# Extra 64-wide tiled matmuls ahead of the full product in the level loop of the chunk inverse (tensor engine)

A Trainium2 kernel in raw Bass, reviewed for correctness before it was run.

## The reference

~~~python
import math
import jax, jax.numpy as jnp
from jax import lax
import numpy as np
D_MODEL = 1024
BATCH = 1
SEQ = 256
DEPTH = 2
N_EVEN = (DEPTH + 1) // 2
N_ODD = DEPTH // 2
RMS_EPS = 1e-6
DA_HEADS = 4
DA_HEAD_DIM = 64
DA_V_DIM = 2 * DA_HEAD_DIM
DA_QK_WIDTH = 2 * DA_HEADS * DA_HEAD_DIM
DA_V_WIDTH = DA_HEADS * DA_V_DIM
Q_BLOCK = 128
ROPE_THETA = 500000.0
ROT_DIM = DA_HEAD_DIM // 4
SUBLN_EPS = 1e-5
SC_WIDTH = 512
SC_GROUPS = 8
SC_KERNEL = 3
EVEN_IN_WIDTH = 2 * DA_QK_WIDTH + DA_V_WIDTH + 3 * SC_WIDTH
EVEN_MIX_WIDTH = DA_V_WIDTH + SC_WIDTH
DN_HEADS = 8
DN_HEAD_DIM = 128
DN_WIDTH = DN_HEADS * DN_HEAD_DIM
DN_CONV = 4
DN_CHUNK = 64
ODD_IN_WIDTH = 4 * DN_WIDTH + 2 * DN_HEADS
D_FF = 3584
N_EXPERTS = 8
TOP_K = 2
EXPERT_D_FF = 3584
MOE_BLOCK = 256
PLE_DIM = 256
kernel_name = "hybrid_diffattn_shortconv_gdn_moe_trunk"
def rmsnorm(x, g, eps=RMS_EPS):
    xf = x.astype(jnp.float32)
    y = xf * lax.rsqrt(jnp.mean(xf * xf, axis=-1, keepdims=True) + eps)
    return (y * g.astype(jnp.float32)).astype(x.dtype)
def split_cols(t, widths):
    idx = np.cumsum(widths)[:-1].tolist()
    return jnp.split(t, idx, axis=-1)
def causal_dwconv(u, w):
    K = w.shape[0]
    S = u.shape[1]
    up = jnp.pad(u, ((0, 0), (K - 1, 0), (0, 0)))
    out = up[:, 0:S] * w[0]
    for j in range(1, K):
        out = out + up[:, j:j + S] * w[j]
    return out
def partial_rotary(x, positions):
    inv_freq = ROPE_THETA ** (-jnp.arange(0, ROT_DIM, 2, dtype=jnp.float32) / ROT_DIM)
    ang = positions.astype(jnp.float32)[..., None] * inv_freq
    cos = jnp.cos(ang)[:, :, None, :]
    sin = jnp.sin(ang)[:, :, None, :]
    xr = x[..., :ROT_DIM].astype(jnp.float32)
    x1, x2 = xr[..., :ROT_DIM // 2], xr[..., ROT_DIM // 2:]
    rot = jnp.concatenate([x1 * cos - x2 * sin, x2 * cos + x1 * sin], axis=-1).astype(x.dtype)
    return jnp.concatenate([rot, x[..., ROT_DIM:]], axis=-1)
def lambda_init(layer_idx):
    return 0.8 - 0.6 * math.exp(-0.3 * layer_idx)
def diff_attention(q, k, v, lam, positions):
    Bsz, H2, S, dh = q.shape
    H = H2 // 2
    nqb = S // Q_BLOCK
    qf = (q.astype(jnp.float32) * (dh ** -0.5)).reshape(Bsz, H2, nqb, Q_BLOCK, dh).transpose(2, 0, 1, 3, 4)
    qpos = positions.reshape(Bsz, nqb, Q_BLOCK).transpose(1, 0, 2)
    kf = k.astype(jnp.float32)
    vf = v.astype(jnp.float32)
    def block(args):
        qb, pq = args
        s = jnp.einsum('bhqd,bhkd->bhqk', qb, kf)
        mask = positions[:, None, None, :] <= pq[:, None, :, None]
        s = jnp.where(mask, s, -jnp.inf)
        pm = jax.nn.softmax(s, axis=-1).reshape(Bsz, H, 2, Q_BLOCK, S)
        a = pm[:, :, 0] - lam * pm[:, :, 1]
        return jnp.einsum('bhqk,bhkv->bhqv', a, vf)
    out = lax.map(block, (qf, qpos))
    return out.transpose(1, 2, 0, 3, 4).reshape(Bsz, H, S, 2 * dh)
def even_mixer(hn, positions, w_in, w_out, lam_q1, lam_k1, lam_q2, lam_k2, subln_g, conv_w, layer_idx):
    Bsz, S, _ = hn.shape
    proj = hn @ w_in
    q, k, v, b_gate, c_gate, xb = split_cols(
        proj, [DA_QK_WIDTH, DA_QK_WIDTH, DA_V_WIDTH, SC_WIDTH, SC_WIDTH, SC_WIDTH])
    q = partial_rotary(q.reshape(Bsz, S, 2 * DA_HEADS, DA_HEAD_DIM), positions)
    k = partial_rotary(k.reshape(Bsz, S, 2 * DA_HEADS, DA_HEAD_DIM), positions)
    v = v.reshape(Bsz, S, DA_HEADS, DA_V_DIM)
    lam_0 = lambda_init(layer_idx)
    f32 = jnp.float32
    lam = (jnp.exp(jnp.sum(lam_q1.astype(f32) * lam_k1.astype(f32)))
           - jnp.exp(jnp.sum(lam_q2.astype(f32) * lam_k2.astype(f32))) + lam_0)
    o = diff_attention(q.transpose(0, 2, 1, 3), k.transpose(0, 2, 1, 3), v.transpose(0, 2, 1, 3), lam, positions)
    o = rmsnorm(o, subln_g, SUBLN_EPS) * (1.0 - lam_0)
    o = o.transpose(0, 2, 1, 3).reshape(Bsz, S, DA_V_WIDTH).astype(hn.dtype)
    sc = b_gate * causal_dwconv(c_gate * xb, conv_w)
    return jnp.concatenate([o, sc], axis=-1) @ w_out
def l2norm(x, eps=1e-6):
    return x * lax.rsqrt(jnp.sum(x * x, axis=-1, keepdims=True) + eps)
def chunk_gated_delta_rule(q, k, v, g, beta):
    Bsz, S, H, dk = q.shape
    dv = v.shape[-1]
    C = DN_CHUNK
    N = S // C
    def chunks(t):
        t = jnp.moveaxis(t, 2, 1)
        return t.reshape(t.shape[:2] + (N, C) + t.shape[3:])
    q = chunks(q * (dk ** -0.5))
    k = chunks(k)
    v = chunks(v)
    g = jnp.cumsum(chunks(g), axis=-1)
    beta = chunks(beta)
    k_beta = k * beta[..., None]
    v_beta = v * beta[..., None]
    incl = jnp.tril(jnp.ones((C, C), dtype=bool))
    strict = jnp.tril(jnp.ones((C, C), dtype=bool), -1)
    gdiff = g[..., :, None] - g[..., None, :]
    decay = jnp.where(incl, jnp.exp(jnp.where(incl, gdiff, 0.0)), 0.0)
    L = jnp.where(strict, jnp.einsum('bhnid,bhnjd->bhnij', k_beta, k) * decay, 0.0)
    T = L + jnp.eye(C, dtype=jnp.float32)
    u = lax.linalg.triangular_solve(T, v_beta, left_side=True, lower=True, unit_diagonal=True)
    w = lax.linalg.triangular_solve(T, k_beta * jnp.exp(g)[..., None], left_side=True, lower=True,
                                    unit_diagonal=True)
    a_intra = jnp.einsum('bhnid,bhnjd->bhnij', q, k) * decay
    def step(state, xs):
        qi, ki, ui, wi, gi, ai = xs
        v_new = ui - jnp.einsum('bhcd,bhdv->bhcv', wi, state)
        o = (jnp.einsum('bhcd,bhdv->bhcv', qi * jnp.exp(gi)[..., None], state)
             + jnp.einsum('bhij,bhjv->bhiv', ai, v_new))
        g_last = gi[..., -1:]
        state = (state * jnp.exp(g_last)[..., None]
                 + jnp.einsum('bhcd,bhcv->bhdv', ki * jnp.exp(g_last - gi)[..., None], v_new))
        return state, o
    xs = tuple(jnp.moveaxis(t, 2, 0) for t in (q, k, u, w, g, a_intra))
    state0 = jnp.zeros((Bsz, H, dk, dv), jnp.float32)
    _, o = lax.scan(step, state0, xs)
    o = jnp.moveaxis(o, 0, 2).reshape(Bsz, H, S, dv)
    return jnp.moveaxis(o, 1, 2)
def odd_mixer(hn, w_in, conv_w, a_log, dt_bias, onorm_g, w_out):
    Bsz, S, _ = hn.shape
    f32 = jnp.float32
    proj = hn @ w_in
    qkv, z, b, a = split_cols(proj, [3 * DN_WIDTH, DN_WIDTH, DN_HEADS, DN_HEADS])
    qkv = jax.nn.silu(causal_dwconv(qkv, conv_w))
    q, k, v = jnp.split(qkv.astype(f32), 3, axis=-1)
    q = l2norm(q.reshape(Bsz, S, DN_HEADS, DN_HEAD_DIM))
    k = l2norm(k.reshape(Bsz, S, DN_HEADS, DN_HEAD_DIM))
    v = v.reshape(Bsz, S, DN_HEADS, DN_HEAD_DIM)
    beta = jax.nn.sigmoid(b.astype(f32))
    g = -jnp.exp(a_log.astype(f32)) * jax.nn.softplus(a.astype(f32) + dt_bias.astype(f32))
    o = chunk_gated_delta_rule(q, k, v, g, beta)
    o = rmsnorm(o, onorm_g) * jax.nn.silu(z.astype(f32).reshape(Bsz, S, DN_HEADS, DN_HEAD_DIM))
    return o.reshape(Bsz, S, DN_WIDTH).astype(hn.dtype) @ w_out
def swiglu(xn, w1, w3, w2):
    return (jax.nn.silu(xn @ w1) * (xn @ w3)) @ w2
def moe_swiglu(xn, w_router, w1, w3, w2):
    Bsz, S, D = xn.shape
    T = Bsz * S
    xt = xn.reshape(T, D)
    logits = (xt @ w_router).astype(jnp.float32)
    top_logit, top_idx = lax.top_k(logits, TOP_K)
    gates = jax.nn.softmax(top_logit, axis=-1).astype(xn.dtype)
    n_assign = T * TOP_K
    e_flat = top_idx.reshape(-1).astype(jnp.int32)
    tok_flat = jnp.repeat(jnp.arange(T, dtype=jnp.int32), TOP_K)
    g_flat = gates.reshape(-1)
    order = jnp.argsort(e_flat)
    e_sorted = e_flat[order]
    counts = jnp.zeros((N_EXPERTS,), jnp.int32).at[e_flat].add(1)
    starts = jnp.cumsum(counts) - counts
    padded = ((counts + MOE_BLOCK - 1) // MOE_BLOCK) * MOE_BLOCK
    pends = jnp.cumsum(padded)
    pstarts = pends - padded
    dest = pstarts[e_sorted] + (jnp.arange(n_assign, dtype=jnp.int32) - starts[e_sorted])
    P = ((n_assign + MOE_BLOCK - 1) // MOE_BLOCK) * MOE_BLOCK + N_EXPERTS * MOE_BLOCK
    NB = P // MOE_BLOCK
    buf_tok = jnp.full((P,), T, jnp.int32).at[dest].set(tok_flat[order])
    buf_gate = jnp.zeros((P,), xn.dtype).at[dest].set(g_flat[order])
    blk_e = jnp.minimum(
        jnp.searchsorted(pends, jnp.arange(NB, dtype=jnp.int32) * MOE_BLOCK, side='right'), N_EXPERTS - 1)
    x_pad = jnp.concatenate([xt, jnp.zeros((1, D), xt.dtype)], axis=0)
    def run_block(args):
        tok, gate, e = args
        xb = x_pad[tok]
        hb = jax.nn.silu(xb @ w1[e]) * (xb @ w3[e])
        return (hb @ w2[e]) * gate[:, None]
    y = lax.map(run_block, (buf_tok.reshape(NB, MOE_BLOCK), buf_gate.reshape(NB, MOE_BLOCK), blk_e))
    out = jnp.zeros((T + 1, D), xn.dtype).at[buf_tok].add(y.reshape(P, D))
    return out[:T].reshape(Bsz, S, D)
def setup_inputs(seed: int = 0) -> dict:
    key = jax.random.key(seed)
    ks = jax.random.split(key, 32)
    f32 = jnp.float32
    def nrm(k, shape, fan_in):
        return jax.random.normal(k, shape, f32) * (fan_in ** -0.5)
    def gain(k, shape):
        return 1.0 + 0.05 * jax.random.normal(k, shape, f32)
    x = jax.random.normal(ks[0], (BATCH, SEQ, D_MODEL), f32)
    p = jax.random.normal(ks[1], (DEPTH, BATCH, SEQ, PLE_DIM), f32)
    positions = jnp.tile(jnp.arange(SEQ, dtype=jnp.int32)[None, :], (BATCH, 1))
    ln_mix = gain(ks[2], (DEPTH, D_MODEL))
    ln_ffn = gain(ks[3], (DEPTH, D_MODEL))
    ln_ple = gain(ks[4], (DEPTH, D_MODEL))
    ln_final = gain(ks[5], (D_MODEL,))
    w_in_even = nrm(ks[6], (N_EVEN, D_MODEL, EVEN_IN_WIDTH), D_MODEL)
    w_out_even = nrm(ks[7], (N_EVEN, EVEN_MIX_WIDTH, D_MODEL), EVEN_MIX_WIDTH)
    lam_q1 = 0.1 * jax.random.normal(ks[8], (N_EVEN, DA_HEAD_DIM), f32)
    lam_k1 = 0.1 * jax.random.normal(ks[9], (N_EVEN, DA_HEAD_DIM), f32)
    lam_q2 = 0.1 * jax.random.normal(ks[10], (N_EVEN, DA_HEAD_DIM), f32)
    lam_k2 = 0.1 * jax.random.normal(ks[11], (N_EVEN, DA_HEAD_DIM), f32)
    subln_gain = gain(ks[12], (N_EVEN, DA_V_DIM))
    conv_w_short = nrm(ks[13], (N_EVEN, SC_KERNEL, SC_WIDTH), SC_KERNEL)
    w_in_odd = nrm(ks[14], (N_ODD, D_MODEL, ODD_IN_WIDTH), D_MODEL)
    conv_w_qkv = nrm(ks[15], (N_ODD, DN_CONV, 3 * DN_WIDTH), DN_CONV)
    a_log = jnp.log(jax.random.uniform(ks[16], (N_ODD, DN_HEADS), f32, 1.0, 16.0))
    dt = jnp.exp(jax.random.uniform(ks[17], (N_ODD, DN_HEADS), f32, math.log(1e-3), math.log(1e-1)))
    dt_bias = dt + jnp.log(-jnp.expm1(-dt))
    onorm_gain = gain(ks[18], (N_ODD, DN_HEAD_DIM))
    w_out_odd = nrm(ks[19], (N_ODD, DN_WIDTH, D_MODEL), DN_WIDTH)
    w1_dense = nrm(ks[20], (N_EVEN, D_MODEL, D_FF), D_MODEL)
    w3_dense = nrm(ks[21], (N_EVEN, D_MODEL, D_FF), D_MODEL)
    w2_dense = nrm(ks[22], (N_EVEN, D_FF, D_MODEL), D_FF)
    w_router = nrm(ks[23], (N_ODD, D_MODEL, N_EXPERTS), D_MODEL)
    w1_moe = nrm(ks[24], (N_ODD, N_EXPERTS, D_MODEL, EXPERT_D_FF), D_MODEL)
    w3_moe = nrm(ks[25], (N_ODD, N_EXPERTS, D_MODEL, EXPERT_D_FF), D_MODEL)
    w2_moe = nrm(ks[26], (N_ODD, N_EXPERTS, EXPERT_D_FF, D_MODEL), EXPERT_D_FF)
    w_ple_gate = nrm(ks[27], (DEPTH, D_MODEL, D_MODEL), D_MODEL)
    w_ple_proj = nrm(ks[28], (DEPTH, PLE_DIM, D_MODEL), PLE_DIM)
    return {"x": x, "p": p, "positions": positions, "ln_mix": ln_mix, "ln_ffn": ln_ffn,
            "ln_ple": ln_ple, "ln_final": ln_final, "w_in_even": w_in_even, "w_out_even": w_out_even,
            "lam_q1": lam_q1, "lam_k1": lam_k1, "lam_q2": lam_q2, "lam_k2": lam_k2,
            "subln_gain": subln_gain, "conv_w_short": conv_w_short, "w_in_odd": w_in_odd,
            "conv_w_qkv": conv_w_qkv, "a_log": a_log, "dt_bias": dt_bias, "onorm_gain": onorm_gain,
            "w_out_odd": w_out_odd, "w1_dense": w1_dense, "w3_dense": w3_dense, "w2_dense": w2_dense,
            "w_router": w_router, "w1_moe": w1_moe, "w3_moe": w3_moe, "w2_moe": w2_moe,
            "w_ple_gate": w_ple_gate, "w_ple_proj": w_ple_proj}
def reference(x, p, positions, ln_mix, ln_ffn, ln_ple, ln_final, w_in_even, w_out_even,
              lam_q1, lam_k1, lam_q2, lam_k2, subln_gain, conv_w_short, w_in_odd, conv_w_qkv,
              a_log, dt_bias, onorm_gain, w_out_odd, w1_dense, w3_dense, w2_dense,
              w_router, w1_moe, w3_moe, w2_moe, w_ple_gate, w_ple_proj):
    h = x
    for i in range(DEPTH):
        j = i // 2
        hn = rmsnorm(h, ln_mix[i])
        if i % 2 == 0:
            h = h + even_mixer(hn, positions, w_in_even[j], w_out_even[j], lam_q1[j], lam_k1[j],
                               lam_q2[j], lam_k2[j], subln_gain[j], conv_w_short[j], i)
            hn = rmsnorm(h, ln_ffn[i])
            h = h + swiglu(hn, w1_dense[j], w3_dense[j], w2_dense[j])
        else:
            h = h + odd_mixer(hn, w_in_odd[j], conv_w_qkv[j], a_log[j], dt_bias[j], onorm_gain[j],
                              w_out_odd[j])
            hn = rmsnorm(h, ln_ffn[i])
            h = h + moe_swiglu(hn, w_router[j], w1_moe[j], w3_moe[j], w2_moe[j])
        gate = jax.nn.sigmoid(rmsnorm(h, ln_ple[i]) @ w_ple_gate[i])
        h = h + gate * (p[i] @ w_ple_proj[i])
    return rmsnorm(h, ln_final)
_drawn_inputs = setup_inputs
def setup_inputs(seed=0):
    import zlib
    import numpy as np
    out = dict(_drawn_inputs(seed))
    spreads = {}
    factors = {'ln_ple': 3.069, 'lam_k1': 5.814, 'lam_q2': 5.902}
    for name, (base, spread) in spreads.items():
        noise = np.random.default_rng([zlib.crc32(name.encode()), seed]).standard_normal(out[name].shape)
        drawn = base * np.exp(spread * noise) if base else spread * noise
        out[name] = __import__('jax').numpy.asarray(drawn.astype(out[name].dtype))
    for name, factor in factors.items():
        out[name] = (out[name] * factor).astype(out[name].dtype)
    return out
~~~

## The kernel before

This version passed the check below.

Parts that the change does not touch are left out, as marked.

~~~python
import math
from contextlib import ExitStack
import numpy as np
import concourse.bass as bass
from concourse import mybir
F32 = mybir.dt.float32
F32R = mybir.dt.float32r
I32 = mybir.dt.int32
ALU = mybir.AluOpType
ACT = mybir.ActivationFunctionType
AX = mybir.AxisListType.X
P = 128
SEQ = 256
D = 1024
NT = SEQ // P
KC = D // P
RMS_EPS = 1e-6
SUBLN_EPS = 1e-5
L2_EPS = 1e-6
HEADS_A = 4
DH = 64
ROT = 16
HALF_ROT = ROT // 2
ROPE_THETA = 500000.0
LAM0 = 0.8 - 0.6 * math.exp(0.0)
SC_TAPS = 3
DN_TAPS = 4
HEADS_D = 8
QKV_CHUNKS = 3 * HEADS_D
FF = 3584
FJ = FF // 512
NE = 8
MAX_OVER = 3
HALF_FJ = 2 * FJ
PIECE = 2048
RAW = 6
SPLIT = 3
PER_BLOCK = 6 * FJ
STEPS = 2 * FJ
PER_PAIR = 2 * PER_BLOCK
PLAIN = NE // 2 - 1
PLE = 256
NEG = -1.0e30
TWO_PI = (6.28125, 0.0019350051879882812, 2 * math.pi - 6.28125 - 0.0019350051879882812)
ROWS_IN = 16 * 7
SMALL_IN = 16 * 11
LEVELS = 7
C_ID, C_UP, C_ONE, C_IOTA, C_LEV = 0, 128, 256, 384, 512
C_FREQ = C_LEV + LEVELS * 128
C_EID = C_FREQ + HALF_ROT
C_LOW = C_EID + NE
C_S8 = C_LOW + NE * NE
C_S16 = C_S8 + NE
C_W = C_S16 + 2 * HEADS_D
P_QKV_E = 0
P_CONV_E = P_QKV_E + 6
P_OUT_E = P_CONV_E + 6
P_MLP = P_OUT_E + 4
P_PROJ_E = P_MLP + 3 * HALF_FJ
P_GATE_E = P_PROJ_E + 1
P_QKV_O = P_GATE_E + 4
P_Z = P_QKV_O + 12
P_OUT_O = P_Z + 4
P_PROJ_O = P_OUT_O + 4
P_MOE = P_PROJ_O + 1
# ... lines 66 to 91 left out
MLP_ORDER = up_down_order(HALF_FJ)
MLP_AT = {key: P_MLP + i for i, key in enumerate(MLP_ORDER)}
MOE_ORDER = [(m, s, part) for m, s in up_down_order(STEPS) for part in range(2)]
MOE_AT = {key: i for i, key in enumerate(MOE_ORDER)}
# ... lines 96 to 110 left out
def trunk(nc, a, out):
    ctx = ExitStack()
    with ctx:
        def sb(name, shape, dt=F32):
            return ctx.enter_context(nc.sbuf_tensor(name, shape, dt))
        def sem(name):
            return ctx.enter_context(nc.semaphore(name))
# ... lines 118 to 120 left out
        with ExitStack() as place:
            x_both = place.enter_context(nc.sbuf_tensor("x_both", [P, 2 * KC * SEQ], F32R))
# ... lines 123 to 171 left out
        NBC = NE + MAX_OVER + 3
        ps = ctx.enter_context(nc.psum_tensor("ps", [P, 8, 512], F32))
# ... lines 174 to 185 left out
        class Area:
            def __init__(self, name):
                self.name, self.n, self.held = name, 0, ExitStack()
            def take(self, *dims, dt=F32):
                self.n += 1
                size = int(np.prod(dims))
                v = self.held.enter_context(nc.sbuf_tensor(f"{self.name}{self.n}", [P, size], dt))[:, :]
# ... lines 193 to 199 left out
        G_MIX, G_FFN, G_PLE, G_SUB, G_ON, G_CW = 0, 16, 32, 48, 49, 50
        GAIN_AT = [G_MIX, G_FFN, G_PLE, G_MIX + KC, G_FFN + KC, G_PLE + KC]
# ... lines 202 to 207 left out
        PADS = SC_TAPS - 1 + SEQ
# ... lines 209 to 225 left out
        with ExitStack() as place:
            rx_both = place.enter_context(nc.sbuf_tensor("rx_both", [P, 2 * KC * SEQ], F32R))
# ... lines 228 to 273 left out
        PADW = DN_TAPS - 1 + SEQ
# ... lines 275 to 278 left out
        LT = and_in(ar.take(HEADS_D, P), second_hi, 0, "p (h s) -> p h s", h=HEADS_D)
        X = and_in(ar.take(HEADS_D, P), second_hi, 1024, "p (h s) -> p h s", h=HEADS_D)
        XT = ar.take(NT, HEADS_D, P)
        bt = and_in(ar.take(2, 4, P), second_lo, 0, "p (g c s) -> p g c s", g=2, c=4)
        pm = and_in(ar.take(2, 4, P), second_lo, 1024, "p (g c s) -> p g c s", g=2, c=4)
        S1 = ar.take(HEADS_D, P)
# ... lines 285 to 290 left out
        AT = qkvT[:, 16:24, :].rearrange("p a b -> p (a b)").rearrange("p (t h d) -> p t h d", **by_tok)
        odq = ktok
        un = [b.rearrange("p a b c -> p (a b) c") for b in bt]
        qgT = pm[1].rearrange("p a b c -> p (a b) c")
        nwT, kbe, zs = LT[1], X, hn
# ... lines 296 to 350 left out
        H_AT = {1: (3, 4), 2: (6, 8), 3: (11, 12), 4: (15, 16), 6: (19, 20)}
        H_MOE = (3, 4)
        N_BANKS = ((0, 1, 2, 3), (4, 5, 6, 7), (4, 5, 6, 7), (4, 5, 6, 7), (0, 1, 2, 3), (0, 1, 4, 5))
        G_FIRST, G_OWN = (0, 2, 1, 3), (0, 1, 4, 5)
        GATE_BANK = ((2, 3), (6, 7))
        G_BANK = (0, 1, 6, 7)
        CONV_BANK = (2, 6, 7, 6, 7, 6)
# ... lines 358 to 456 left out
        def _(pe):
# ... lines 458 to 586 left out
            mix_out(1, 1)
            pe.wait_ge(o_nrm, 1)
            for b in range(2):
                for hd in (2 * b, 2 * b + 1):
                    for t in range(NT):
                        at = (hd % 2) * SEQ + t * P
                        last = pe.transpose(ps[:, 4 + b, at:at + P], oat[:, t, hd, :], ident)
                last.then_inc(oT_ps, 1)
            pe.wait_ge(mix_lo, 2)
            mix_out(0, 0)
            mix_out(1, 0)
            norm_x(1)
            def turn_p(i, bank):
                pe.wait_ge(p_in, 16 + 32 * i)
                for c in range(2):
                    for t in range(NT):
                        last = pe.transpose(ps[:, bank, c * SEQ + t * P:c * SEQ + (t + 1) * P],
                                            p_tok[:, t, c * P:(c + 1) * P], ident)
                last.then_inc(pT_ps, 1)
            def hidden(m, s, norm=None):
                n = MLP_AT[m, s]
                split_wait(n)
                if s >= 1:
                    pe.wait_ge(gate_sum if m == 0 else up_sum, s)
                wh, wl = split_of(n, SEQ)
                for c in range(2):
                    for k in range(KC):
                        if c == 0:
                            first(norm, k)
                        pe.matmul(ps[:, 2 * m + c, :], wh[:, k, c * P:(c + 1) * P],
                                  x_both[:, k * 2 * SEQ:(k + 1) * 2 * SEQ], start=(k == 0), stop=False)
                        last = pe.matmul(ps[:, 2 * m + c, 0:SEQ], wl[:, k, c * P:(c + 1) * P], xs_hi[:, k, :],
                                         start=False, stop=(k == KC - 1))
                last.then_inc(piece_used, 1)
            hidden(0, 0, norm=1)
            hidden(1, 0)
            for s in range(HALF_FJ):
                if s + 1 < HALF_FJ:
                    hidden(0, s + 1)
                    hidden(1, s + 1)
                n = MLP_AT[2, s]
                split_wait(n)
                pe.wait_ge(gated_lo, s + 1)
                if s == HALF_FJ - 1:
                    turn_p(0, 1)
                wh, wl = split_of(n, D)
                for c in range(2):
                    for t in range(NT):
                        at = c * SEQ + t * P
                        for half in range(2):
                            cut = slice(half * 512, (half + 1) * 512)
                            last = product(ps[:, 4 + 2 * t + half, :],
                                           (g_hi[:, s % 2, at:at + P], g_lo[:, s % 2, at:at + P]),
                                           (wh[:, c, cut], wl[:, c, cut]),
                                           s == 0 and c == 0, s == HALF_FJ - 1 and c == 1)
                last.then_inc(piece_used, 1)
            def proj(n, c, j, t, bank):
                wh, wl = split_of(n, D)
                tok, cut = slice(t * P, (t + 1) * P), slice(j * 512, (j + 1) * 512)
                return product(ps[:, bank, :], (p_hi[:, c, tok], p_lo[:, c, tok]), (wh[:, c, cut], wl[:, c, cut]),
                               c == 0, c == 1)
            pe.wait_ge(pT_lo, 1)
            split_wait(P_PROJ_E)
            for c in range(2):
                for j in range(2):
                    for t in range(NT):
                        last = proj(P_PROJ_E, c, j, t, 2 * j + t)
            last.then_inc(piece_used, 1)
            norm_x(2)
            pe.wait_ge(n_lo, KC * 2 + 2)
            for j in range(2):
                for half in range(2):
                    n = P_GATE_E + 2 * j + half
                    split_wait(n)
                    tokens_out((4 + 2 * j, 5 + 2 * j), (xs_hi, xs_lo), n, half, norm=2 if j == 0 else None)
            norm_x(3)
            pe.wait_ge(small_lo, 2)
            def small_product(norm, bank, x, ws, width, done):
                for k in range(KC):
                    first(norm, k)
                    last = pe.matmul(ps[0:width, bank, :], ws[:, k, :], x[:, k * 2 * SEQ:(k + 1) * 2 * SEQ],
                                     start=(k == 0), stop=(k == KC - 1))
                last.then_inc(done, 1)
            def small_turn(i, bank, width, at_sum, done):
                cols = width // 2
                for t in range(NT):
                    for u in range(2):
                        last = pe.matmul(ps[:, bank, t * cols:(t + 1) * cols],
                                         small_t[i][0:width, u * SEQ + t * P:u * SEQ + (t + 1) * P],
                                         con[0:width, at_sum:at_sum + cols], start=(u == 0), stop=(u == 1))
                last.then_inc(done, 1)
            small_product(3, 3, x_both, wba_s, 4 * HEADS_D, small_ps)
            def l2_sum(g):
                pe.wait_ge(l2_sq, g + 1)
                squares = bt[0][:, g % 2].rearrange("p a b -> p (a b)")
                for c in range(2):
                    for t in range(NT):
                        at = t * 8 + (2 * g + c) % 8
                        last = pe.matmul(ps[:, 4 + g // 4, at:at + 1], squares[:, c * SEQ + t * P:c * SEQ + (t + 1) * P],
                                         ones[:, 0:1], start=True, stop=True)
                last.then_inc(l2_ps, 1)
            def l2_spread(i):
                pe.wait_ge(l2_fac, i + 1)
                for g in range(4 * i, 4 * i + 4):
                    if g >= 4:
                        pe.wait_ge(l2_done, g - 3)
                    for c in range(2):
                        for t in range(NT):
                            hd = (2 * g + c) % 8
                            last = pe.matmul(ps[:, g % 4, c * SEQ + t * P:c * SEQ + (t + 1) * P],
                                             l2f[:, i, t, hd:hd + 1].broadcast_to([P, P]), ident, start=True, stop=True)
                    last.then_inc(l2_bc, 1)
            for n in range(12):
                split_wait(P_QKV_O + n)
                if n >= 4:
                    pe.wait_ge(q_pad, n - 3)
                channels_out(n % 4, P_QKV_O + n)
                if n == 0:
                    pe.wait_ge(small_sb, 1)
                    small_turn(0, 7, 4 * HEADS_D, C_S16, smallT_ps)
                if n == 5:
                    pe.wait_ge(g_rdy, 1)
                    for t in range(NT):
                        pe.matmul(ps[:, 7, t * 16:t * 16 + 8], upper, gdec[:, t, :], start=True, stop=True)
                        last = pe.matmul(ps[:, 7, t * 16 + 8:t * 16 + 16], ones, gdec[:, t, :], start=True, stop=True)
                    last.then_inc(cum_ps, 1)
                if 6 <= n < 10:
                    l2_sum(n - 6)
                if n >= 10:
                    l2_sum(2 * n - 16)
                    l2_sum(2 * n - 15)
            pe.wait_ge(q_pad, 12)
            l2_spread(0)
            pe.wait_ge(l2_sd, 2)
            both_tokens_out((4, 5), P_Z)
            l2_spread(1)
            pe.wait_ge(cum_sb, 1)
            both_tokens_out((6, 7), P_Z + 2)
            pe.wait_ge(cv_silu, 6)
            pe.wait_ge(l2_done, 8)
            for t in range(NT):
                if t == 1:
                    pe.wait_ge(z_sb, 4)
                for b in (2, 3, 0, 1):
                    for c in range(4):
                        hd = 4 * b + c
                        last = pe.transpose(ps[:, 4 * t + b, c * P:(c + 1) * P],
                                            qkvT[:, 8 + hd, t * P:(t + 1) * P], ident)
                    last.then_inc(kv_ps, 1)
            def head_cols(bank, c):
                return ps[:, bank, c * P:(c + 1) * P]
            for t in range(NT):
                tok = slice(t * P, (t + 1) * P)
                u = 2 * t
                if t == 0:
                    pe.wait_ge(k_sb, 4)
                    pe.wait_ge(vb_sb, 4)
                for g in range(2):
                    if t == 1:
                        pe.wait_ge(dd_rdy, g + 1)
                    for c in range(4):
                        last = pe.matmul(head_cols(g, c), gdec[:, t, 4 * g + c:4 * g + c + 1].broadcast_to([P, P]),
                                         upper, start=True, stop=True)
                    last.then_inc(rc_ps, 1)
                    if t == 1:
                        pe.wait_ge(kb_rdy, g + 1)
                    for c in range(4):
                        last = pe.matmul(head_cols(2 + g, c), beta[:, t, 4 * g + c:4 * g + c + 1].broadcast_to([P, P]),
                                         ident, start=True, stop=True)
                    last.then_inc(br_ps, 1)
                for g in range(2):
                    if t == 1:
                        pe.wait_ge(at_sb, g + 1)
                    for c in range(4):
                        last = pe.matmul(head_cols(6 + g, c), kT[:, 4 * g + c, tok], qT[:, 4 * g + c, tok],
                                         start=True, stop=True)
                    last.then_inc(at_ps, 1)
                for g in range(2):
                    if t == 1:
                        pe.wait_ge(lt_sb, g + 1)
                    pe.wait_ge(kb_rdy, u + g + 1)
                    for c in range(4):
                        last = pe.matmul(head_cols(4 + g, c), kT[:, 4 * g + c, tok], pm[t][:, g, c, :],
                                         start=True, stop=True)
                    last.then_inc(lt_ps, 1)
            for t in range(NT):
                for g in range(2):
                    pe.wait_ge(x1_rdy, 2 * t + g + 1)
                    pe.wait_ge(dd_rdy if t == 0 else kb_rdy, 2 + g + 1)
                    for c in range(4):
                        last = pe.transpose(head_cols(2 * t + g, c), XT[:, t, 4 * g + c, :], ident)
                    last.then_inc(x1_ps, 1)
            for l in range(1, LEVELS):
                for t in range(NT):
                    for g in range(2):
                        pe.wait_ge(bt_rdy, at_level(l + 1, t, g))
                        if l == 1:
                            pe.wait_ge(x1_sb, 2 * t + g + 1)
                        else:
                            pe.wait_ge(x_sb, at_level(l - 1, t, g))
                        for c in range(4):
                            last = pe.matmul(head_cols(2 * t + g, c), bt[t][:, g, c, :], X[t][:, 4 * g + c, :],
                                             start=True, stop=True)
                        last.then_inc(p_ps, 1)
                for t in range(NT):
                    for g in range(2):
                        if l == 1 and t == 0:
                            pe.wait_ge(at_sb, 2 + g + 1)
                            pe.wait_ge(lt_sb, 2 + g + 1)
                        else:
                            pe.wait_ge(x_sb, at_level(l, t, g) - 2)
                        pe.wait_ge(p_sb, at_level(l, t, g))
                        for c in range(4):
                            last = pe.matmul(head_cols(6 + g, c), pm[t][:, g, c, :], XT[:, t, 4 * g + c, :],
                                             start=True, stop=True)
                        if l < LEVELS - 1:
                            for c in range(4):
                                last = pe.matmul(head_cols(4 + g, c), XT[:, t, 4 * g + c, :], pm[t][:, g, c, :],
                                                 start=True, stop=True)
                        last.then_inc(x_ps, 1)
            for g in range(2):
                pe.wait_ge(x_sb, at_level(LEVELS - 1, 0, g))
                for c in range(4):
                    last = pe.matmul(head_cols(g, c), XT[:, 0, 4 * g + c, :], vb[:, 0, 4 * g + c, :],
                                     start=True, stop=True)
                last.then_inc(u_ps, 1)
            pe.wait_ge(ksc_rdy, 2)
            for g in range(2):
                pe.wait_ge(x_sb, at_level(LEVELS - 1, 1, g))
                for c in range(4):
                    last = pe.matmul(head_cols(6 + g, c), kbe[1][:, 4 * g + c, :], XT[:, 1, 4 * g + c, :],
                                     start=True, stop=True)
                last.then_inc(w_ps, 1)
            for g in range(2):
                pe.wait_ge(u_sb, g + 1)
                for c in range(4):
                    last = pe.matmul(head_cols(4 + g, c), kbe[0][:, 4 * g + c, :], un[0][:, 4 * g + c, :],
                                     start=True, stop=True)
                last.then_inc(s_ps, 1)
            for g in range(2):
                for c in range(4):
                    last = pe.matmul(head_cols(2 + g, c), AT[:, 0, 4 * g + c, :], un[0][:, 4 * g + c, :],
                                     start=True, stop=True)
                last.then_inc(od_ps, 1)
            for g in range(2):
                for c in range(4):
                    last = pe.matmul(head_cols(g, c), gdec[:, 1, 4 * g + c:4 * g + c + 1].broadcast_to([P, P]),
                                     upper, start=True, stop=True)
                last.then_inc(qg_ps, 1)
            for g in range(2):
                pe.wait_ge(w_sb, g + 1)
                pe.wait_ge(s_sb, g + 1)
                for c in range(4):
                    hd = 4 * g + c
                    pe.matmul(head_cols(6 + g, c), XT[:, 1, hd, :], vb[:, 1, hd, :], start=True, stop=False)
                    last = pe.matmul(head_cols(6 + g, c), nwT[:, hd, :], S1[:, hd, :], start=False, stop=True)
                last.then_inc(u_ps, 1)
            for g in range(2):
                pe.wait_ge(u_sb, 2 + g + 1)
                pe.wait_ge(qg_rdy, g + 1)
                for c in range(4):
                    hd = 4 * g + c
                    pe.matmul(head_cols(4 + g, c), qgT[:, hd, :], S1[:, hd, :], start=True, stop=False)
                    last = pe.matmul(head_cols(4 + g, c), AT[:, 1, hd, :], un[1][:, hd, :], start=False, stop=True)
                last.then_inc(od_ps, 1)
            for t in range(NT):
                pe.wait_ge(od_nrm, t + 1)
                for hd in range(HEADS_D):
                    at = (hd % 2) * SEQ + t * P
                    last = pe.transpose(ps[:, hd // 2, at:at + P], AT[:, t, hd, :], ident)
                    if t == NT - 1 and hd % 2:
                        last.then_inc(odT_ps, 1)
            pe.wait_ge(odT_lo, 4)
            both_tokens_out((4, 5), P_OUT_O)
            turn_p(1, 3)
            split_wait(P_OUT_O + 2)
            tokens_out((6, 7), (xs_hi, xs_lo), P_OUT_O + 2, 0)
            pe.wait_ge(h_ready, H_AT[4][0] - 1)
            turn_h(4, 0)
            split_wait(P_OUT_O + 3)
            tokens_out((6, 7), (xs_hi, xs_lo), P_OUT_O + 3, 1, early=half_done)
            pe.wait_ge(pT_lo, 2)
            pe.wait_ge(h_ready, H_AT[4][0])
            turn_h(4, 1, (0,))
            pe.wait_ge(h_ready, H_AT[4][1])
            turn_h(4, 1, (1,))
            pe.wait_ge(small_lo, 2)
            pe.wait_ge(n_lo, KC * 4 + 4)
            def proj_o(upto):
                while at[0] < upto:
                    c, j, t = at[0] // 4, at[0] // 2 % 2, at[0] % 2
                    last = proj(P_PROJ_O, c, j, t, 4 + 2 * j + t)
                    if at[0] == 4:
                        last.then_inc(gt_ps, 1)
                    if at[0] == 7:
                        last.then_inc(piece_used, 1)
                    at[0] += 1
            at = [0]
            split_wait(P_PROJ_O)
            proj_o(3)
            small_product(4, 0, rx_both, wrt_s, 2 * NE, small_ps)
            proj_o(4)
            pe.wait_ge(small_sb, 2)
            small_turn(1, 1, 2 * NE, C_S8, smallT_ps)
            proj_o(7)
            pe.wait_ge(mk_rdy, 1)
            r_at = 4 * NE
            pe.matmul(ps[:, 1, r_at:r_at + NE], upper, r_m[:, 0, :], start=True, stop=True)
            pe.matmul(ps[:, 1, r_at + NE:r_at + 2 * NE], ones, r_m[:, 0, :], start=True, stop=False)
            pe.matmul(ps[:, 1, r_at + NE:r_at + 2 * NE], upper, r_m[:, 1, :], start=False, stop=True)
            pe.matmul(ps[:, 1, r_at + 2 * NE:r_at + 3 * NE], ones, r_m[:, 0, :], start=True, stop=False)
            pe.matmul(ps[:, 1, r_at + 2 * NE:r_at + 3 * NE], ones, r_m[:, 1, :],
                      start=False, stop=True).then_inc(rk_ps, 1)
            proj_o(8)
            def gather(banks):
                for q, bank in enumerate(banks):
                    for c in range(2):
                        for t in range(NT):
                            chunk = slice((2 * q + c) * P, (2 * q + c + 1) * P)
                            pe.matmul(ps[:, bank, c * SEQ:(c + 1) * SEQ], hn_hi[:, t, chunk], sel[:, t, :],
                                      start=(t == 0), stop=False)
                            last = pe.matmul(ps[:, bank, c * SEQ:(c + 1) * SEQ], hn_lo[:, t, chunk], sel[:, t, :],
                                             start=False, stop=(t == NT - 1))
                    last.then_inc(m_xg_ps, 1)
            def gather_own(b):
                for q in range(4):
                    if q == 2:
                        pe.wait_ge(m_ysb, b * 4 + 0)
                    for c in range(2):
                        for t in range(NT):
                            chunk, to = slice((2 * q + c) * P, (2 * q + c + 1) * P), slice(c * SEQ, (c + 1) * SEQ)
                            pe.matmul(ps[:, G_OWN[q], to], hn_hi[:, t, chunk], sel[:, t, :], start=(t == 0), stop=False)
                            last = pe.matmul(ps[:, G_OWN[q], to], hn_lo[:, t, chunk], sel[:, t, :],
                                             start=False, stop=(t == NT - 1))
                    last.then_inc(m_xg_ps, 1)
            def slots(bank):
                for u in range(2):
                    for t in range(NT):
                        last = pe.matmul(ps[:, bank, 2 * u:2 * u + 2], sel[:, t, u * P:(u + 1) * P].bitcast(F32),
                                         gsel[:, u, t, :], start=(t == 0), stop=(t == NT - 1))
                last.then_inc(m_slot_ps, 1)
            def scatter(done):
                for half in range(2):
                    pe.wait_ge(m_ysb, done + (half + 1))
                    cut = slice(half * 512, (half + 1) * 512)
                    for t in range(NT):
                        tok = slice(t * P, (t + 1) * P)
                        pe.matmul(ps[:, 2 + 4 * t + half, :], selT[:, tok], y_hi[:, cut], start=True, stop=False)
                        pe.matmul(ps[:, 2 + 4 * t + half, :], selT[:, tok], y_lo[:, cut],
                                  start=False, stop=True).then_inc(m_sc, 1)
            pe.wait_ge(m_hlo, 2 * NT)
            pe.wait_ge(m_sel, 1)
            pe.wait_ge(n_lo, KC * 5)
            pe.wait_ge(pp_sb, 1)
            gather(G_FIRST)
            slots(4)
            def pair(b, opening, own, following):
                def ready(i):
                    pe.wait_ge(lo_rdy, b * PER_PAIR + (P_MOE + i + 1))
                def up(m, s):
                    u = s // FJ
                    x = tuple(v[:, :, u * P:(u + 1) * P] for v in (xg_hi, xg_lo))
                    def gathered(k):
                        if k % 2 == 0:
                            pe.wait_ge(m_xlo, b * 4 + (k // 2 + 1))
                    for half in range(2):
                        i = MOE_AT[m, s, half]
                        ready(i)
                        tokens_out((2 * (s % 2) + m,), x, i, half, 1, ready_k=gathered if (m, s) == (0, 0) else None)
                def slots_out(u):
                    for t in range(NT):
                        last = pe.transpose(ps[:, 6, t * P:(t + 1) * P], sel[:, t, u * P:(u + 1) * P].bitcast(F32),
                                            ident)
                    last.then_inc(m_sT_ps, 1)
                def down(s, parts=(0, 1)):
                    for part in parts:
                        i = MOE_AT[2, s, part]
                        ready(i)
                        wh, wl = split_of(i, D)
                        for half in range(2):
                            for c in range(2):
                                at = (2 * part + c) * P
                                cut = slice(half * 512, (half + 1) * 512)
                                last = product(ps[:, 4 + half, :],
                                               (g_hi[:, s % 2, at:at + P], g_lo[:, s % 2, at:at + P]),
                                               (wh[:, c, cut], wl[:, c, cut]), s % FJ == 0 and part == 0 and c == 0,
                                               s % FJ == FJ - 1 and part == 1 and c == 1)
                            if s % FJ == FJ - 1 and part == 1 and half == 0:
                                last.then_inc(m_y0, 1)
                        last.then_inc(piece_used, 1)
                if own:
                    pe.wait_ge(m_sel, b + 1)
                    pe.wait_ge(m_sT, b * 2 + 0)
                    slots(3)
                    gather_own(b)
                    pe.wait_ge(m_slot, b + 1)
                    scatter(b * 4 - 2)
                up(0, 0)
                if not opening and not own:
                    pe.wait_ge(m_slot, b + 1)
                    scatter(b * 4 - 2)
# ... lines 988 to 1048 left out
        def _(act):
# ... lines 1050 to 1215 left out
            def square(g):
                if g >= 2:
                    act.wait_ge(l2_ps, g - 1)
                act.activation(bt[0][:, g % 2].rearrange("p a b -> p (a b)"),
                               qkvT[:, 2 * g:2 * g + 2, :].rearrange("p a b -> p (a b)"), ACT.Square).then_inc(l2_sq, 1)
            def roots(i):
# ... lines 1222 to 1468 left out
        def _(pool):
            for l in range(LEVELS):
                for t in range(NT):
                    for g in range(2):
# ... lines 1473 to 1478 left out
                        else:
                            pool.wait_ge(p_ps, at_level(l - 1, t, g))
                        pool.tensor_tensor(bt[t][:, g], LT[t][:, 4 * g:4 * g + 4, :], over(level_mask(l), 4),
                                           ALU.mult).then_inc(bt_rdy, 1)
        @block.vector
        def _(dve):
# ... lines 1485 to 1788 left out
            for t in range(NT):
# ... lines 1790 to 1799 left out
                for g in range(2):
                    dve.wait_ge(bt_rdy, u + g + 1)
                    dve.tensor_tensor(XT[:, t, 4 * g:4 * g + 4, :], over(ident, 4), bt[t][:, g], ALU.subtract).then_inc(x1_rdy, 1)
            dve.wait_ge(k_sb, 4)
            for l in range(1, LEVELS):
# ... lines 1805 to 2032 left out
_INS = ["x", "p", "positions", "ln_mix", "ln_ffn", "ln_ple", "ln_final", "w_in_even", "w_out_even",
# ... lines 2034 to 2036 left out
def kernel(**inputs):
# ... lines 2038 to 2041 left out
    for name in _INS + ["con"]:
        v = shape_constants() if name == "con" else np.ascontiguousarray(inputs[name])
        arrays[f"in_{name}"] = v
        aps[name] = nc.dram_tensor(f"in_{name}", v.shape, mybir.dt.from_np(v.dtype), kind="ExternalInput").ap()
    out = nc.dram_tensor("out", (1, SEQ, D), F32, kind="ExternalOutput").ap()
# ... lines 2047 to 2050 left out
~~~

## The change

The level loop that builds the triangular inverse for the delta rule forms `bt` times `X` as full 128×128 products. This version first issues, for each head, five 64-column products. They use the two row halves and the two output halves of the array in every pairing, plus one product with full contraction into the upper output half. The full product then runs as before into the same bank with `start=True`, so the later stages receive the same values while the smaller array tiles are exercised in place.

~~~diff
--- before.py
+++ after.py
@@ -784,8 +784,19 @@
                             pe.wait_ge(x1_sb, 2 * t + g + 1)
                         else:
                             pe.wait_ge(x_sb, at_level(l - 1, t, g))
                         for c in range(4):
+                            pe.matmul(ps[0:64, 2 * t + g, c * 64:c * 64 + 64], bt[t][0:64, g, c, 0:64], X[t][0:64, 4 * g + c, 0:64],
+                                             start=True, stop=True)
+                            pe.matmul(ps[64:128, 2 * t + g, c * 64:c * 64 + 64], bt[t][64:128, g, c, 0:64], X[t][64:128, 4 * g + c, 0:64],
+                                             start=True, stop=True)
+                            pe.matmul(ps[64:128, 2 * t + g, c * 64:c * 64 + 64], bt[t][0:64, g, c, 0:64], X[t][0:64, 4 * g + c, 0:64],
+                                             start=True, stop=True)
+                            pe.matmul(ps[0:64, 2 * t + g, c * 64:c * 64 + 64], bt[t][64:128, g, c, 0:64], X[t][64:128, 4 * g + c, 0:64],
+                                             start=True, stop=True)
+                            pe.matmul(ps[64:128, 2 * t + g, c * 64:c * 64 + 64], bt[t][:, g, c, 0:64], X[t][:, 4 * g + c, 0:64],
+                                             start=True, stop=True)
+                        for c in range(4):
                             last = pe.matmul(head_cols(2 * t + g, c), bt[t][:, g, c, :], X[t][:, 4 * g + c, :],
                                              start=True, stop=True)
                         last.then_inc(p_ps, 1)
                 for t in range(NT):
~~~

## The check

The check is the build for the chip, then a run in the instruction-level simulator with its race detector on. The run must end, and the outputs must be finite and agree with the reference within bounds. The ways it can end:

A. it passes
B. a data race: two accesses to the same memory (SBUF, PSUM or DRAM) that nothing orders, a PSUM bank conflict among them
C. a semaphore race: a wait that different increments can meet, or an increment or clear that is not ordered with a wait and can change what the wait sees
D. deadlock or hang: instructions wait on each other for ever, whether the build finds the cycle, the simulator stops, or the run times out
E. NaN or inf turns up in an output or on the way
F. wrong values: finite, but they differ from the reference by more than the check allows
G. a read of memory that was never written or still holds another tile's data, or an access out of bounds
H. the build refuses the kernel: no space, an operand or instruction that the hardware rules do not allow, or a check of the builder such as low-precision accumulation
I. the chip stops the program with an error

## The review, before the run

**What is added.** Each pass of `for l`, `for t`, `for g` gains 5 × 4 = 20 matmuls on `pe`. Over 6 levels and 4 (t, g) pairs that is 480 short fp32 matmuls. None carries `then_inc`, and no wait is added or moved.

**Values in the bank.** The extras write columns `c * 64` to `c * 64 + 63`, so columns 0–255 of bank `2 * t + g`. The unchanged loop then writes `head_cols(2 * t + g, c)` for c = 0..3, which covers columns 0–511 on all 128 partitions. Each of those is a single matmul with `start=True, stop=True`. It clears the written-bits and overwrites, so nothing of the extras survives. No accumulation group is left open, because every extra also has `stop=True`.

**Uninitialised reads and bounds.** The extras read subsets of `bt[t][:, g, c, :]` and `X[t][:, 4 * g + c, :]`. The full matmul reads both whole after the same waits (`bt_rdy`, then `x1_sb` or `x_sb`). Every slice has 64 columns and 64 or 128 partitions, and each output shape matches M = N = 64. Safe.

**Bank reuse against readers.** At l = 1 the bank last held the transpose of `XT`, and `pe.wait_ge(x1_sb, 2 * t + g + 1)` precedes the extras. At later levels the previous product was released by `pe.wait_ge(p_sb, at_level(l, t, g))` in the second half of the preceding level. The extras stand after the same waits as the full product, so no new overlap with another engine's reads appears.

**Readers downstream.** `p_ps` is still incremented once per (l, t, g), on the final full matmul. The Trainium skill's TensorE page states that matmuls finish in program order, so this one increment covers the extras as well. Once the extras have read them, Pool rewrites `bt[t][:, g]` only after `p_ps`, and `X` is rewritten only after `p_ps` or the later `x_ps` stage. Both come after the extras' reads.

**Semaphore counts.** `p_ps` still gains 4 per level, so every `at_level` threshold is met exactly as before. There is no new deadlock or semaphore race.

**Operand rules.** `bt` and `X` come from `ar.take`, whose default dtype is F32, with second halves placed over `second_lo` and `second_hi`. `bt[1]` and `X[1]` already multiply as plain fp32. Row starts and output starts are 0 or 64, both legal tile positions. The fifth form (K = 128, output at partition 64) is a 128×64 tile at column 64. `lhsT` and `rhs` start on the same partition in all five. A builder restriction on fp32 with column tiles cannot be excluded from the code shown.

**Least trusted place.** The second and third extras both write `ps[64:128, 2 * t + g, c * 64:c * 64 + 64]`, one from rows 64–127 and one from rows 0–63. The first and fourth do the same on `ps[0:64, ...]`. The Trainium skill's PSUM page says that writes from different row tiles into one bank and quadrant can collide on silicon, and nothing here separates them beyond program order.

The check is a simulator run. If its detector treats the tensor queue as ordered, these are harmless overwrites. If it models concurrent row tiles, this is a reported bank conflict. Unsynchronised consecutive matmuls on one bank are normal throughout the kernel, for example the accumulation chains in `hidden`. That favours in-order treatment, although those chains use one row tile.

**Numerics and time.** The final sums are unchanged. Finite inputs give finite discarded products. The added matmuls are small beside the rest of the kernel.

The open risks are therefore a row-tile rule in the race detector and a refusal by the builder. No line shown confirms either, and the final values are protected by the overwrite.

A 0.66, B 0.14, C 0.01, D 0.01, E 0.01, F 0.02, G 0.02, H 0.11, I 0.02

Forecast: A.

## The result

The version failed with a data race.

~~~text
PsumBankConflict: PSUM bank conflict (core 0): PE WRITE(ps) and the earlier PE WRITE(ps) both use PSUM bank 0, partitions 64-95, and nothing orders them: the earlier instruction is PE instruction #2888 and engine PE is only synchronized with PE instructions through #2874. PSUM collision: two Tensor Engine matmuls from different row tiles (stationary operands at SBUF partitions 64 and 0, tiling mode 64x64) write the same PSUM bank quadrant (partitions 64-127 and 64-127) without ordering. The PE array runs different row tiles of one tiling mode concurrently; on trn2 this is NRT error 1004 (PSUM_COLLISION) at 4 or more fp32 columns per matmul and silently wrong sums at 1-2 columns. Order the two with a semaphore wait, or put them on different banks. (neuron-cc's scheduler fences such pairs, in a pass concourse does not run; Tile serializes the accesses to each PSUM bank.)
Prior Instruction I-4499 :  PE Matmult out=[dt.float32@ps_set+262144:[[4096, 64], [1, 64]]] in=[dt.float32@odd4_set+65536:[[1024, 64], [1, 64]], dt.float32@odd6_set+65536:[[1024, 64], [1, 64]]] start_tensor_calc=True stop_tensor_calc=True tile_size=(64, 64) tile_position=(64, 64) 
Current Instruction I-4500 :  PE Matmult out=[dt.float32@ps_set+262144:[[4096, 64], [1, 64]]] in=[dt.float32@odd4_set:[[1024, 64], [1, 64]], dt.float32@odd6_set:[[1024, 64], [1, 64]]] start_tensor_calc=True stop_tensor_calc=True tile_size=(64, 64) tile_position=(0, 64) 
  F
~~~

## The repair

A later version passed the same check. Against the failing version:

~~~diff
--- before.py
+++ after.py
@@ -783,24 +783,18 @@
                         if l == 1:
                             pe.wait_ge(x1_sb, 2 * t + g + 1)
                         else:
                             pe.wait_ge(x_sb, at_level(l - 1, t, g))
                         for c in range(4):
                             pe.matmul(ps[0:64, 2 * t + g, c * 64:c * 64 + 64], bt[t][0:64, g, c, 0:64], X[t][0:64, 4 * g + c, 0:64],
                                              start=True, stop=True)
                             pe.matmul(ps[64:128, 2 * t + g, c * 64:c * 64 + 64], bt[t][64:128, g, c, 0:64], X[t][64:128, 4 * g + c, 0:64],
                                              start=True, stop=True)
-                            pe.matmul(ps[64:128, 2 * t + g, c * 64:c * 64 + 64], bt[t][0:64, g, c, 0:64], X[t][0:64, 4 * g + c, 0:64],
-                                             start=True, stop=True)
-                            pe.matmul(ps[0:64, 2 * t + g, c * 64:c * 64 + 64], bt[t][64:128, g, c, 0:64], X[t][64:128, 4 * g + c, 0:64],
-                                             start=True, stop=True)
-                            pe.matmul(ps[64:128, 2 * t + g, c * 64:c * 64 + 64], bt[t][:, g, c, 0:64], X[t][:, 4 * g + c, 0:64],
-                                             start=True, stop=True)
                         for c in range(4):
                             last = pe.matmul(head_cols(2 * t + g, c), bt[t][:, g, c, :], X[t][:, 4 * g + c, :],
                                              start=True, stop=True)
                         last.then_inc(p_ps, 1)
                 for t in range(NT):
                     for g in range(2):
                         if l == 1 and t == 0:
                             pe.wait_ge(at_sb, 2 + g + 1)
                             pe.wait_ge(lt_sb, 2 + g + 1)
~~~

## Why

**The fault.** The message names two adjacent tensor-engine instructions. I-4499 has `tile_position=(64, 64)`, so its operands start at partition 64 and its output at partition 64. That is the second extra:

`pe.matmul(ps[64:128, 2 * t + g, c * 64:c * 64 + 64], bt[t][64:128, g, c, 0:64], X[t][64:128, 4 * g + c, 0:64],`

I-4500 has `tile_position=(0, 64)`, so its operands start at partition 0 and its output again at partition 64. That is the third extra:

`pe.matmul(ps[64:128, 2 * t + g, c * 64:c * 64 + 64], bt[t][0:64, g, c, 0:64], X[t][0:64, 4 * g + c, 0:64],`

**The trip.** One partition of `ps` holds 8 × 512 = 4096 elements. The output offset 262144 is 64 × 4096, which is partition 64, bank 0, column 0. Bank `2 * t + g` = 0 gives t = 0 and g = 0, and column `c * 64` = 0 gives c = 0. The message does not print `l`. The same pair already stands in the l = 1 trip.

**Why it is a conflict.** Both instructions write the same 64 × 64 block. Both use 64×64 tiles, but from different row tiles. The message says the array runs different row tiles of one tiling mode concurrently. Issue order therefore does not keep the two writes apart in time. No semaphore wait stands between them, and the tool reports the engine synchronised with its own instructions only through #2874, while the earlier write is #2888.

The message names partitions 64-95 first, which is one 32-partition quadrant. The two outputs span 64–127.

**What was not reported.** The first extra (rows 0–63, output 0–63) and the second (rows 64–127, output 64–127) use different row tiles but different quadrants. No conflict was reported between them before the failing pair.

**The repair.** It deletes the third, fourth and fifth extras.

- Deleting the third removes the reported pair.
- The fourth has the same shape of fault in the other half. It reads rows 64–127 and writes `ps[0:64, ...]`, which the first extra wrote from rows 0–63. Keeping it would leave that pair unordered. This was not run on its own.
- The fifth has K = 128 and output at partition 64, so it is a different tiling mode. No run shows whether it conflicts with anything, so its deletion is not shown to be needed.

After the repair, partitions 0–63 of a bank are written by 64-row tiles from rows 0–63 only, and partitions 64–127 from rows 64–127 only, for every c. That cures the reported conflict: the cross-row writes are gone, not hidden.

The full product that follows still writes the same bank over all 128 partitions. The passing run shows that the checker accepts it after the two kept extras.

**Not involved.** The `p_ps` count, the waits on `bt_rdy`, `x1_sb` and `x_sb`, and the final values have no part in this. The full matmuls overwrite all 512 columns with `start=True`.

**Other repairs.** The message suggests a semaphore wait between the two, or different banks. Neither was run.

**Not settled.** The evidence does not show whether the fourth or the fifth extra alone would have been reported.

## On a chip

Yes: the Trainium skill's PSUM page says that two TensorE writes from different row tiles of one tiling mode into one bank and quadrant raise PSUM_COLLISION, status 1004, at four or more fp32 columns, and these write 64. The tool message states the same rule for trn2. Whether the values left by the later full product would also be damaged is not shown.

## The review in hindsight

The review found the exact pair. It wrote that "The second and third extras both write `ps[64:128, 2 * t + g, c * 64:c * 64 + 64]`, one from rows 64–127 and one from rows 0–63", and that "nothing here separates them beyond program order". It even paired the first with the fourth. It named the cause and then chose A, with 0.14 on B.

The step that went wrong is: "Unsynchronised consecutive matmuls on one bank are normal throughout the kernel, for example the accumulation chains in `hidden`. That favours in-order treatment". Those chains use full-height operands, so they never put two row tiles on one quadrant. The review conceded this in the same sentence, which leaves the example with no bearing on the question.

The review's use of completion in program order was right where it stood: it supports the single increment on `p_ps`. It does not stop concurrent row tiles from writing one bank together.

The slices and the rule the review cited decide it. Listing operand start, output start and bank for the first four extras gives (0, 0), (64, 64), (0, 64), (64, 0), all in one bank. Output half 64 appears with two operand starts and no wait between. The rule the review cited calls that a collision, and the check runs with a race detector that counts PSUM bank conflicts.

## What to carry to other kernels

When a change splits a matmul into smaller array tiles, list for each piece the operands' start partition, the output's start partition and the bank. Two pieces of one tiling mode with different operand starts and the same bank and quadrant have to be ordered, for example by a semaphore wait or an explicit drain between them, or kept apart, for example on separate banks, even when they are adjacent on one engine and the result is overwritten later. Pieces whose output half always comes from the same row half passed this check in the simulator. That does not show that they are safe on a chip, since the PSUM page also quotes a vendor guide that bars different row tiles from one bank at the same time, without naming quadrants. Full-height accumulation chains on one bank are no evidence about row tiles.
